# A change to a kernel

A Trainium2 kernel in Tile for eight cores. Each change is traced through the code before it is run; then its result is given, and at the end why.

## The inputs

From the reference program:

~~~python
D_MODEL = 1024
BATCH = 1
SEQ = 512
DEPTH = 1
NSA_HEADS = 8
NSA_KV_GROUPS = 2
NSA_HEAD_DIM = 64
CMP_LEN = 32
CMP_STRIDE = 16
CMP_HIDDEN = 256
SEL_BLOCK = 64
SEL_TOPK = 16
WINDOW = 512
MLA_HEADS = 8
MLA_NOPE = 64
MLA_ROPE = 32
MLA_V = 64
MLA_Q_RANK = 384
MLA_KV_RANK = 256
ROPE_THETA = 10000.0
D_FF = 4 * D_MODEL
Q_BLOCK = 128
EPS = 1e-6
FORCE_BONUS = 1000.0
NSA_HG = NSA_HEADS // NSA_KV_GROUPS
NSA_Q_DIM = NSA_HEADS * NSA_HEAD_DIM
NSA_KV_DIM = NSA_KV_GROUPS * NSA_HEAD_DIM
IN_SPLITS = (NSA_Q_DIM, NSA_KV_DIM, NSA_KV_DIM, NSA_KV_DIM, NSA_KV_DIM, NSA_KV_DIM, NSA_KV_DIM,
             3 * NSA_HEADS, MLA_Q_RANK, MLA_KV_RANK, MLA_ROPE, D_MODEL, D_MODEL)
IN_DIM = sum(IN_SPLITS)
kernel_name = 'hybrid_nsa_mla_gated_block'
_drawn_inputs = setup_float32
def setup_float32(seed: int = 0) -> dict:
    key = jax.random.key(0)
    ks = jax.random.split(key, 24)
    f32 = jnp.float32
    def nrm(k, shape, scale):
        return jax.random.normal(k, (DEPTH,) + shape, f32) * scale
    def gain(k, n):
        return 1.0 + 0.05 * jax.random.normal(k, (DEPTH, n), f32)
    dqk = MLA_NOPE + MLA_ROPE
    return {
        'x': jax.random.normal(ks[0], (BATCH, SEQ, D_MODEL), f32),
        'c': jax.random.normal(ks[1], (BATCH, D_MODEL), f32),
        'w_ada': nrm(ks[2], (D_MODEL, 6 * D_MODEL), 0.5 * D_MODEL ** -0.5),
        'b_ada': nrm(ks[3], (6 * D_MODEL,), 0.01),
        'g_mix': gain(ks[4], D_MODEL),
        'w_in': nrm(ks[5], (D_MODEL, IN_DIM), D_MODEL ** -0.5),
        'pe_ck': nrm(ks[6], (CMP_LEN, NSA_HEAD_DIM), 0.1),
        'w_ck1': nrm(ks[7], (CMP_LEN * NSA_HEAD_DIM, CMP_HIDDEN), (CMP_LEN * NSA_HEAD_DIM) ** -0.5),
        'w_ck2': nrm(ks[8], (CMP_HIDDEN, NSA_HEAD_DIM), CMP_HIDDEN ** -0.5),
        'pe_cv': nrm(ks[9], (CMP_LEN, NSA_HEAD_DIM), 0.1),
        'w_cv1': nrm(ks[10], (CMP_LEN * NSA_HEAD_DIM, CMP_HIDDEN), (CMP_LEN * NSA_HEAD_DIM) ** -0.5),
        'w_cv2': nrm(ks[11], (CMP_HIDDEN, NSA_HEAD_DIM), CMP_HIDDEN ** -0.5),
        'g_cq': gain(ks[12], MLA_Q_RANK),
        'w_uq': nrm(ks[13], (MLA_Q_RANK, MLA_HEADS * dqk), MLA_Q_RANK ** -0.5),
        'g_ckv': gain(ks[14], MLA_KV_RANK),
        'w_uk': nrm(ks[15], (MLA_KV_RANK, MLA_HEADS * MLA_NOPE), MLA_KV_RANK ** -0.5),
        'w_uv': nrm(ks[16], (MLA_KV_RANK, MLA_HEADS * MLA_V), MLA_KV_RANK ** -0.5),
        'w_o_nsa': nrm(ks[17], (NSA_Q_DIM, D_MODEL), NSA_Q_DIM ** -0.5),
        'w_o_mla': nrm(ks[18], (MLA_HEADS * MLA_V, D_MODEL), (MLA_HEADS * MLA_V) ** -0.5),
        'w_out': nrm(ks[19], (D_MODEL, D_MODEL), D_MODEL ** -0.5),
        'g_mlp': gain(ks[20], D_MODEL),
        'w_fc1': nrm(ks[21], (D_MODEL, D_FF), D_MODEL ** -0.5),
        'w_fc2': nrm(ks[22], (D_FF, D_MODEL), D_FF ** -0.5),
        'g_final': 1.0 + 0.05 * jax.random.normal(ks[23], (D_MODEL,), f32),
    }
def setup_float32(seed=0):
    import zlib
    import numpy as np
    out = dict(_drawn_inputs(seed))
    spreads = {}
    factors = {'b_ada': 3.367,
     'g_mix': 4.93,
     'pe_ck': 8.0,
     'w_ck1': 2.674,
     'pe_cv': 6.42,
     'g_cq': 8.0,
     'g_ckv': 8.0,
     'g_mlp': 3.844}
    for name, (base, spread) in spreads.items():
        noise = np.random.default_rng([zlib.crc32(name.encode()), seed]).standard_normal(out[name].shape)
        drawn = base * np.exp(spread * noise) if base else spread * noise
        out[name] = __import__('jax').numpy.asarray(drawn.astype(out[name].dtype))
    for name, factor in factors.items():
        out[name] = (out[name] * factor).astype(out[name].dtype)
    return out
def setup_inputs():
    return {k: jnp.asarray(v).astype(jnp.bfloat16) for k, v in setup_float32(0).items()}
~~~

## The kernel

This version passes the check below. Parts that the changes do not touch are left out, as marked.

~~~python
import numpy as np
from concourse import mybir, bass
RG = [list(range(8))]
ACT = mybir.ActivationFunctionType
ALU = mybir.AluOpType
AX = mybir.AxisListType
BF = mybir.dt.bfloat16
FH = mybir.dt.float16
F32 = mybir.dt.float32
EPS = 1e-6
BIG = 1e30
def input_shard_spec():
    a = ("core_a", "core_b", "hbm")
    b = ("core_b", "hbm")
    return {
        "c": (None, a),
        "w_ada": (None, a, None),
        "w_uq": (None, None, a),
        "w_uk": (None, None, a),
        "w_uv": (None, None, a),
        "w_ck1": (None, b, None),
        "w_cv1": (None, b, None),
# ... lines 23 to 30 left out
C_ONE, C_QM, C_SLOPE, C_VAL = 0, 8, 10, 11
NT = 12
H_MQ, H_BLK, H_FOLD, H_CE = 0, 128, 256, 320
NH = 352
# ... lines 35 to 37 left out
    core = np.zeros((8, 128, NT), np.float32)
# ... lines 39 to 64 left out
    return core, np.concatenate([h, c], 1).astype(f), w.astype(f), np.eye(128, dtype=f), j.astype(f)
def kernel(tc, ins, outs):
    nc = tc.nc
    V, A, P, T, SP = nc.vector, nc.scalar, nc.gpsimd, nc.tensor, nc.sync
# ... lines 69 to 77 left out
    with tc.sbuf_pool(name="sb", bufs=1) as sb, tc.sbuf_pool(name="rot", bufs=3) as rot, tc.psum_pool(name="ps", bufs=2) as ps:
        def S(shape, dt, name):
            return sb.tile(shape, dt, name=name)
        def PT(tag, shape=(128, 512), dt=F32):
            return ps.tile(list(shape), dt, tag=tag, name=tag)
# ... lines 83 to 86 left out
        x_sb = S([128, 4, 1024], BF, "x_sb")
        prm0 = S([64, 128], BF, "prm0")
        prm = S([48, 128], BF, "prm")
        core = S([128, NT], F32, "core")
# ... lines 91 to 93 left out
        jrow = S([1, 512], FH, "jrow")
        A.dma_start(out=adaw[:, 0:2048], in_=ins["w_ada"][0][:, 0:2048])
        A.dma_start(out=x_sb[:, 0], in_=x_tok[:, 0])
        SP.dma_start(out=i16[:], in_=i_t[:, :])
        SP.dma_start(out=ccol[:], in_=ins["c"][0].rearrange("(p o) -> p o", o=1))
        SP.dma_start(out=x_sb[:, 1], in_=x_tok[:, 1])
        SP.dma_start(out=x_sb[:, 2], in_=x_tok[:, 2])
        SP.dma_start(out=x_sb[:, 3], in_=x_tok[:, 3])
        for nm, lo, n in (("b_ada", 0, 48), ("g_mix", 48, 8), ("g_mlp", 56, 8)):
            P.dma_start(out=prm0[lo:lo + n, :], in_=ins[nm][0].rearrange("(c p) -> c p", p=128))
        AB = S([128, 8, 16], F32, "AB")
        AC = S([128, 8, 32], F32, "AC")
        L = S([128, 8, 512], FH, "L")
        LS = S([128, 8, 4], F32, "LS")
        KX = S([128, 2, 512], FH, "KX")
        VG = S([128, 8, 154], FH, "VG")
        HC = S([128, 8, 4, 31], FH, "HC")
        O = [S([128, 8, 256], BF, f"O{i}") for i in range(2)]
        Y = [S([128, 8, 256], BF, f"Y{i}") for i in range(2)]
        X2 = [S([128, 8, 256], BF, f"X2{i}") for i in range(2)]
        XS = S([128, 8, 4], F32, "XS")
        XF = S([128, 4, 128], BF, "XF")
        RS = [S([128, 8, 128], BF, f"RS{i}") for i in range(4)]
        OT = [S([128, 1024], BF, f"OT{i}") for i in range(4)]
        phalf = S([128, 8], F32, "phalf")
        V.memset(phalf[:], 0.5)
        epsc = S([128, 1], F32, "epsc")
        V.memset(epsc[:], EPS)
        mhalf = S([128, 8], F32, "mhalf")
# ... lines 123 to 133 left out
        with tc.collective(
            replica_groups=RG,
            shared_outs=[t[:] for t in (AB, AC, L, LS, KX, VG, HC, XS, XF, *O, *Y, *X2, *RS, *OT)],
            sems=24,
        ) as cc:
            sems = list(cc.sems)
            def exch(dst, src, repeat=None, rearrange=None, sizes=None):
                sm = sems.pop(0)
                inc = cc.remote_dma_broadcast_einops(dst, src, remote_sem=sm, repeat=repeat, rearrange=rearrange, sizes=sizes)
                cc.wait_inc(sm, inc, acquire=[dst])
            AG = "R p f -> S p R f"
            with tc.manual_schedule(engines={mybir.EngineType.PE, mybir.EngineType.Activation, mybir.EngineType.DVE, mybir.EngineType.SP}):
# ... lines 146 to 158 left out
                def warm(n, src):
                    wp = PT("m")
                    for i in range(n):
                        T.matmul(wp[:], lhsT=adaw[:, 0:128], rhs=src, start=True, stop=True)
# ... lines 163 to 183 left out
                def col(lo, n):
                    return win[:, :, bass.ds(lo, n)]
                def loads(gate, *pairs, eng=SP):
                    for o_, i_ in pairs:
                        d = eng.dma_start(out=o_, in_=i_)
                        tc.add_manual_dep(d.ins, gate.ins.name, mybir.DependencyInfo(mybir.DependencyClass.Sync, mybir.DependencyReason.DATA), reason="loads behind an exchange")
# ... lines 190 to 226 left out
                def sq_act(xi, acc_, n):
                    A.activation(out=xj[:, 0, 0:n], in_=xi, func=ACT.Square, accum_out=acc_)
                def sq_dve(xi, acc_, n):
                    V.scalar_tensor_tensor(out=xj[:, 1, 0:n], in0=xi, scalar=1.0, in1=xi, op0=ALU.mult, op1=ALU.mult, accum_out=acc_)
# ... lines 231 to 241 left out
                def diag_act(o_, sc):
                    A.activation(out=o_, in_=i16[:], func=ACT.Copy, scale=sc)
                def diag_dve(o_, sc):
                    V.tensor_scalar(out=o_, in0=i16[:], scalar1=sc, scalar2=None, op0=ALU.mult)
# ... lines 246 to 248 left out
                def make_h(k):
                    xp_ = PT("ab"[k % 2])
                    for tt in range(4):
                        T.matmul(xp_[:, tt * 128:(tt + 1) * 128], lhsT=x_sb[:, tt, k * 128:(k + 1) * 128], rhs=dx[:, tt], start=True, stop=True)
                    if k % 2 == 0:
                        V.tensor_scalar(out=hT[:, k], in0=xp_[:], scalar1=Amix[:, k:k + 1], scalar2=mod[:, k:k + 1], op0=ALU.mult, op1=ALU.add)
                    else:
                        A.activation(out=hT[:, k], in_=xp_[:], func=ACT.Identity, scale=Amix[:, k:k + 1], bias=mod[:, k:k + 1])
                def proj(pt, w):
                    return [lambda k=k: T.matmul(pt, lhsT=w(k), rhs=hT[:, k], start=(k == 0), stop=(k == 7)) for k in range(8)]
                def run(*lists):
                    n = max(len(l) for l in lists)
                    pos = [0] * len(lists)
                    for i in range(n):
                        for j, l in enumerate(lists):
                            while pos[j] < len(l) and pos[j] * n < (i + 1) * len(l):
                                l[pos[j]]()
                                pos[j] += 1
# ... lines 267 to 301 left out
                QZ = S([128, 512], FH, "QZ")
# ... lines 303 to 306 left out
                BJ = S([128, 512], F32, "BJ")
                A.activation(out=BJ[:], in_=bj[:], func=ACT.Copy, scale=core[:, C_SLOPE:C_SLOPE + 1])
                V.scalar_tensor_tensor(out=BJ[:, 384:512], in0=hc[:, H_MQ:H_MQ + 128], scalar=BIG, in1=BJ[:, 384:512], op0=ALU.mult, op1=ALU.add)
                BZ = S([128, 512], F32, "BZ")
# ... lines 311 to 322 left out
                VM = S([128, 4, 65], FH, "VM")
                P.memset(VM[:, :, 64:65], 1.0)
                VC = S([31, 65], FH, "VC")
                P.memset(VC[:, 64:65], 1.0)
                one24 = S([128, 3, 8], F32, "one24")
                for i in range(3):
                    P.tensor_copy(out=one24[:, i], in_=core[:, C_ONE:C_ONE + 8])
                pe16 = S([128, 8], FH, "pe16")
                V.tensor_copy(pe16[:], prmT[:, 64:72])
                zl = PT("c")
                run(proj(zl[:], lambda k: wl[:, k, :]))
                lat = S([128, 512], FH, "lat")
                sql = S([128, 512], BF, "sql")
                A.activation(out=sql[:], in_=zl[:], func=ACT.Square)
                A.activation(out=lat[:], in_=zl[:], func=ACT.Copy, scale=gvec[:, 0:1])
                ck2 = ins["w_ck2"][0].rearrange("(s p) d -> p s d", p=128)
                cv2 = ins["w_cv2"][0].rearrange("(s p) d -> p s d", p=128)
                def branch(q, k, v, nm, bias, dve_copies):
                    st = {}
                    nb = S([128, 4], F32, nm + "nb")
                    js, ps_, pt = {}, {}, {}
                    def smax(qt):
                        n = (qt + 1) * 128
                        s = PT("a")
                        T.matmul(s[:, 0:n], lhsT=q[:, qt * 128:n], rhs=k(0, n), start=True, stop=True)
                        j = js[qt] = rot.tile([128, 512], F32, tag="j", name="j", bufs=3)
                        V.tensor_tensor_reduce(out=j[:, 0:n], in0=s[:, 0:n], in1=bias[:, 384 - qt * 128:512], scale=1.0, scalar=3.0e38, op0=ALU.add, op1=ALU.min, accum_out=nb[:, qt:qt + 1])
                    def sexp(qt):
                        n = (qt + 1) * 128
                        p = ps_[qt] = rot.tile([128, 512], FH, tag="p", name="p", bufs=4)
                        A.activation(out=p[:, 0:n], in_=js[qt][:, 0:n], func=ACT.Exp, scale=-1.0, bias=nb[:, qt:qt + 1])
                    def turn(qt):
                        n = (qt + 1) * 128
                        tp = PT("b", dt=FH)
                        for kt in range(qt + 1):
                            T.transpose(tp[:, kt * 128:(kt + 1) * 128], ps_[qt][:, kt * 128:(kt + 1) * 128], i16[:])
                        t = pt[qt] = rot.tile([128, 512], FH, tag="pt", name="pt", bufs=5)
                        if qt in dve_copies:
                            V.tensor_copy(t[:, 0:n], tp[:, 0:n])
                        else:
                            A.activation(out=t[:, 0:n], in_=tp[:, 0:n], func=ACT.Copy)
                    def pv(qt):
                        if "o" not in st:
                            st["o"] = PT("c", (128, 4, 65))
                        for kt in range(qt + 1):
                            T.matmul(st["o"][:, qt], lhsT=pt[qt][:, kt * 128:(kt + 1) * 128], rhs=v(kt), start=(kt == 0), stop=(kt == qt))
                    def F(fn):
                        return [lambda i=i: fn(i) for i in range(4)]
                    return F(smax), F(sexp), F(turn), F(pv), st
                def vg(br):
                    return lambda kt: VG[:, bass.ds(pe_group + kt, 1), br * 65:br * 65 + 65].rearrange("p o d -> p (o d)")
                def norm(den, gcol, nm):
                    w = S([128, 4], F32, nm + "rw")
                    V.reciprocal(w[:], den)
                    if gcol is not None:
                        V.tensor_tensor(out=w[:], in0=w[:], in1=gate[:, :, gcol], op=ALU.mult)
                    return w
                def bc(w):
                    return w[:].unsqueeze(2).to_broadcast([128, 4, 64])
                QM = S([128, 512], FH, "QM")
                KM = S([128, 512], FH, "KM")
                o_tok = S([128, 4, 128], BF, "o_tok")
                acc = S([128, 4, 64], F32, "acc")
                gate = S([128, 4, 3], F32, "gate")
                s_max, s_exp, s_turn, s_pv, s_st = branch(QZ, lambda a, b: KX[:, 0, a:b], vg(0), "s", BJ, ())
                w_max, w_exp, w_turn, w_pv, w_st = branch(QZ, lambda a, b: KX[:, 1, a:b], vg(1), "w", BJ, ())
                m_max, m_exp, m_turn, m_pv, m_st = branch(QM, lambda a, b: KM[:, a:b], lambda kt: VM[:, kt], "m", BZ, (2, 3))
                zc = PT("c", (128, 248))
                zcm = [lambda k=k: T.matmul(zc[:], lhsT=wkc[:, k], rhs=hTf[:, bass.ds(pe_off + k * 512, 496)].rearrange("p (c e) -> p c e", e=16)[:, :, 0:8], start=(k == 0), stop=(k == 7)) for k in range(8)]
                s_max[0]()
                s_exp[0]()
                s_max[1]()
                zcm[0]()
# ... lines 396 to 408 left out
                lsum = S([128, 2, 4], F32, "lsum")
                V.tensor_reduce(out=lsum[:, 0], in_=LS[:, 0:3].rearrange("p r c -> p c r"), axis=AX.X, op=ALU.add)
                V.tensor_scalar(out=lsum[:, 0], in0=lsum[:, 0], scalar1=96.0 / 384, scalar2=96.0 * EPS, op0=ALU.mult, op1=ALU.add)
                V.tensor_reduce(out=lsum[:, 1], in_=LS[:, 3:5].rearrange("p r c -> p c r"), axis=AX.X, op=ALU.add)
# ... lines 413 to 451 left out
                gt24 = S([128, 4, 3, 8], F32, "gt24")
                V.tensor_tensor(out=gt24[:].rearrange("p t i h -> p t (i h)"), in0=VG[:, 0:4, 130:154], in1=one24[:].rearrange("p i h -> p (i h)").unsqueeze(1).to_broadcast([128, 4, 24]), op=ALU.mult)
                V.tensor_reduce(out=gate[:].rearrange("p t i -> p (t i)"), in_=gt24[:].rearrange("p t i h -> p (t i) h"), axis=AX.X, op=ALU.add)
                V.tensor_tensor(out=kab[64:128, :], in0=qk[64:128, :], in1=wt[64:128, 512:1024], op=ALU.mult)
                V.tensor_copy(uq[:, :, 96:112], uq[:, :, 80:96])
# ... lines 457 to 459 left out
                hpart = S([128, 4, 31], FH, "hpart")
                g_hid = V.tensor_tensor(out=hpart[:], in0=hidq[:, :, :, 0:31].rearrange("p k h c -> p (k h) c"), in1=hbias[:].unsqueeze(2).to_broadcast([128, 4, 31]), op=ALU.add)
                exch(HC[:], hpart[:], repeat="R p v f -> S p R v f")
                loads(
                    g_hid,
                    (adaw[:, 2048:4096], ins["w_ada"][0][:, 2048:4096]),
                    (adaw[:, 4096:6144], ins["w_ada"][0][:, 4096:6144]),
                    (wg[:, :, 0, :], col(pid * 128 + 1976, 128)),
                    (wg[:, :, 1, :], col(pid * 128 + 3000, 128)),
                    (xr[:], x_tok[:, :, bass.ds(pid * 128, 128)]),
                    (wo[0:64], ins["w_o_nsa"][0].rearrange("(s p) n -> p s n", p=64)),
                    (wo[64:128], ins["w_o_mla"][0].rearrange("(s p) n -> p s n", p=64)),
                    (wout[:], ins["w_out"][0].rearrange("(s p) n -> p s n", p=128)),
                    (w1[:, 0:2], w1v[:, 0:2]),
                    (w1[:, 2:4], w1v[:, 2:4]),
                    (w1[:, 4:6], w1v[:, 4:6]),
                    (w1[:, 6:8], w1v[:, 6:8]),
                )
                w_max[2]()
                w_exp[2]()
                rqp = PT("m")
                for tt in range(4):
                    T.matmul(rqp[:, tt * 128:(tt + 1) * 128], lhsT=rqk[:, 0, tt:tt + 1].to_broadcast([128, 128]), rhs=i16n[:], start=True, stop=True)
                tabq = S([128, 512], F32, "tabq")
                V.tensor_tensor(out=tabq[:], in0=rqp[:], in1=wt[:, 0:512], op=ALU.mult)
                qp, kp = PT("a"), PT("c")
                for s in range(3):
                    T.matmul(qp[:], lhsT=uq[:, s], rhs=L[:, s], start=(s == 0), stop=(s == 2))
                V.tensor_tensor(out=QM[:], in0=qp[:], in1=tabq[:], op=ALU.mult)
                rkp = PT("m")
                for tt in range(4):
                    T.matmul(rkp[0:64, tt * 128:(tt + 1) * 128], lhsT=rqk[:, 1, tt:tt + 1].to_broadcast([128, 64]), rhs=i16[:], start=True, stop=True)
                rkb = S([64, 512], F32, "rkb")
                A.activation(out=rkb[:], in_=rkp[0:64, :], func=ACT.Copy)
                for s in range(2):
                    T.matmul(kp[0:64, :], lhsT=ukv[:, s, 0:64], rhs=L[:, 3 + s], start=(s == 0), stop=(s == 1))
                V.tensor_tensor(out=KM[0:64, :], in0=kp[0:64, :], in1=rkb[:], op=ALU.mult)
                krf = PT("c")
                T.matmul(krf[64:128, :], lhsT=hc[64:128, H_FOLD:H_FOLD + 64], rhs=kab[64:128, :], start=True, stop=True)
                A.activation(out=KM[64:128, :], in_=krf[64:128, :], func=ACT.Copy)
                w_max[3]()
                w_exp[3]()
                w_turn[0]()
                w_turn[1]()
                vp = PT("m", (128, 4, 64))
                for tt in range(4):
                    for s in range(2):
                        T.matmul(vp[:, tt], lhsT=L[:, 3 + s, tt * 128:(tt + 1) * 128], rhs=ukv[:, s, 64:128], start=(s == 0), stop=(s == 1))
                V.tensor_tensor(out=VM[:, :, 0:64], in0=vp[:], in1=rqk[:, 1].unsqueeze(2).to_broadcast([128, 4, 64]), op=ALU.mult)
                m_max[0]()
                m_exp[0]()
                m_max[1]()
                m_exp[1]()
                run(s_pv)
                w_turn[2]()
                hsum = PT("m", (128, 4, 31))
                for i in range(4):
                    T.matmul(hsum[:].rearrange("p v c -> p (v c)"), lhsT=i16[:], rhs=HC[:, bass.ds(pe_group + i, 1)].rearrange("p o v c -> p (o v c)"), start=(i == 0), stop=(i == 3))
                hth = S([128, 4, 31], F32, "hth")
                A.activation(out=hth[:], in_=hsum[:], func=ACT.Tanh, scale=0.5)
                m_max[2]()
                w_turn[3]()
                hid = S([128, 4, 31], FH, "hid")
                V.scalar_tensor_tensor(out=hid[:], in0=hth[:], scalar=1.0, in1=hsum[:], op0=ALU.add, op1=ALU.mult)
                m_exp[2]()
                m_max[3]()
                m_turn[0]()
                ckp = PT("m", (128, 2, 64))
                for h2 in range(2):
                    T.matmul(ckp[:, 0, 0:31], lhsT=w2c[:, 0, h2], rhs=hid[:, h2], start=(h2 == 0), stop=(h2 == 1))
                for h2 in range(2):
                    T.matmul(ckp[0:31, 1, :], lhsT=hid[:, 2 + h2], rhs=w2c[:, 1, h2, 0:64], start=(h2 == 0), stop=(h2 == 1))
                KC = S([128, 31], FH, "KC")
                V.tensor_scalar(out=KC[:], in0=ckp[:, 0, 0:31], scalar1=0.5, scalar2=None, op0=ALU.mult)
                V.tensor_scalar(out=VC[:, 0:64], in0=ckp[0:31, 1, :], scalar1=0.5, scalar2=None, op0=ALU.mult)
                A.activation(out=gate[:], in_=gate[:], func=ACT.Tanh, scale=0.5)
                m_exp[3]()
                run(w_pv)
                m_turn[1]()
                cs = PT("m", (128, 4, 31))
                for qt in range(4):
                    T.matmul(cs[:, qt], lhsT=QZ[:, qt * 128:(qt + 1) * 128], rhs=KC[:], start=True, stop=True)
                csm = S([128, 4, 31], F32, "csm")
                V.tensor_tensor(out=csm[:], in0=cs[:], in1=cmb[:], op=ALU.add)
                cnb = S([128, 4], F32, "cnb")
                V.tensor_reduce(out=cnb[:], in_=csm[:], axis=AX.X, op=ALU.min)
                V.tensor_tensor(out=csm[:], in0=cnb[:].unsqueeze(2).to_broadcast([128, 4, 31]), in1=csm[:], op=ALU.subtract)
                V.tensor_scalar(out=gate[:], in0=gate[:], scalar1=0.5, scalar2=0.5, op0=ALU.mult, op1=ALU.add)
                m_turn[2]()
                cp = S([128, 4, 31], FH, "cp")
                A.activation(out=cp[:], in_=csm[:], func=ACT.Exp)
                sw = norm(s_st["o"][:, :, 64], 1, "s")
                V.tensor_tensor(out=acc[:], in0=s_st["o"][:, :, 0:64], in1=bc(sw), op=ALU.mult)
                m_turn[3]()
                ctp = PT("m", (31, 512))
                for qt in range(4):
                    T.matmul(ctp[:, qt * 128:(qt + 1) * 128], lhsT=cp[:, qt], rhs=i16[:], start=True, stop=True)
                cpt = S([31, 512], FH, "cpt")
                A.activation(out=cpt[:], in_=ctp[:], func=ACT.Copy)
                ww = norm(w_st["o"][:, :, 64], 2, "w")
                tmp = S([128, 4, 64], F32, "tmp")
                V.tensor_tensor(out=tmp[:], in0=w_st["o"][:, :, 0:64], in1=bc(ww), op=ALU.mult)
                V.tensor_tensor(out=acc[:], in0=acc[:], in1=tmp[:], op=ALU.add)
                zg0 = PT("a")
                pg0 = proj(zg0[:], lambda k: wg[:, k, 0])
                run(m_pv)
                pg0[0]()
                co = PT("a", (128, 4, 65))
                for qt in range(4):
                    T.matmul(co[:, qt], lhsT=cpt[:, qt * 128:(qt + 1) * 128], rhs=VC[:], start=True, stop=True)
                cw = norm(co[:, :, 64], 0, "c")
                V.tensor_tensor(out=cw[:, 0:1], in0=cw[:, 0:1], in1=core[:, C_VAL:C_VAL + 1], op=ALU.mult)
                tmc = S([128, 4, 64], F32, "tmc")
                V.tensor_tensor(out=tmc[:], in0=co[:, :, 0:64], in1=bc(cw), op=ALU.mult)
                V.tensor_tensor(out=o_tok[:, :, 0:64], in0=acc[:], in1=tmc[:], op=ALU.add)
                mw = norm(m_st["o"][:, :, 64], None, "m")
                for hf in range(2):
                    V.tensor_tensor(out=o_tok[:, 2 * hf:2 * hf + 2, 64:128], in0=m_st["o"][:, 2 * hf:2 * hf + 2, 0:64], in1=mw[:, 2 * hf:2 * hf + 2].unsqueeze(2).to_broadcast([128, 2, 64]), op=ALU.mult)
                pg0[1]()
                pg0[2]()
                pg0[3]()
                adap2 = PT("m", (128, 32))
                for b in range(32):
                    T.matmul(adap2[:, b:b + 1], lhsT=adaw[:, (b + 16) * 128:(b + 17) * 128], rhs=ccol[:], start=True, stop=True)
                ac_mine = S([128, 32], F32, "ac_mine")
                A.activation(out=ac_mine[:], in_=adap2[:], func=ACT.Copy)
                exch(AC[:], ac_mine[:], repeat=AG)
                pg0[4]()
                pg0[5]()
                for hf in range(2):
                    otp = PT("m", (128, 256), BF)
                    for t2 in range(2):
                        T.transpose(otp[:, t2 * 128:(t2 + 1) * 128], o_tok[:, 2 * hf + t2], ib[:])
                    om = S([128, 256], BF, f"om{hf}")
                    if hf == 0:
# ... lines 595 to 599 left out
                for tt in range(4):
                    T.transpose(xrp[:, tt * 128:(tt + 1) * 128], xr[:, tt], ib[:])
                pg0[6]()
                pg0[7]()
                zg1 = PT("b")
                run(proj(zg1[:], lambda k: wg[:, k, 1]))
                xrT = S([128, 512], BF, "xrT")
                A.activation(out=xrT[:], in_=xrp[:], func=ACT.Copy)
                A.activation(out=tg[:, 0], in_=zg0[:], func=ACT.Tanh, scale=0.5)
                A.activation(out=tg[:, 1], in_=zg1[:], func=ACT.Tanh, scale=0.5)
                A.activation(out=expd[:], in_=phalf[:, 0:1], func=ACT.Sqrt)
                loads(
                    g_o,
                    (w2[:, 0:1], w2v[:, 0:1]),
                    (w2[:, 1:2], w2v[:, 1:2]),
                    (w2[:, 2:3], w2v[:, 2:3]),
                )
                V.tensor_reduce(out=mod[:, 16:48], in_=AC[:].rearrange("p r c -> p c r"), axis=AX.X, op=ALU.add)
                V.tensor_tensor(out=mod[:, 16:48], in0=mod[:, 16:48], in1=prmT[:, 16:48], op=ALU.add)
                modh = S([128, 24], FH, "modh")
                V.tensor_copy(modh[:], mod[:, 24:48])
                gta = S([128, 1], F32, "gta")
                gj = S([128, 8], F32, "gj")
                V.scalar_tensor_tensor(out=gj[:], in0=mod[:, 16:24], scalar=0.5, in1=core[:, C_ONE:C_ONE + 8], op0=ALU.mult, op1=ALU.mult, accum_out=gta[:])
                Amlp = S([128, 8], F32, "Amlp")
                V.scalar_tensor_tensor(out=Amlp[:], in0=mod[:, 32:40], scalar=1.0, in1=prmT[:, 56:64], op0=ALU.add, op1=ALU.mult)
                Aown = S([128, 1], F32, "Aown")
                V.scalar_tensor_tensor(out=gj[:], in0=Amlp[:], scalar=1.0, in1=core[:, C_ONE:C_ONE + 8], op0=ALU.mult, op1=ALU.mult, accum_out=Aown[:])
                gtaA = S([128, 1], F32, "gtaA")
                V.tensor_tensor(out=gtaA[:], in0=gta[:], in1=Aown[:], op=ALU.mult)
                gfw = S([128, 8, 16], F32, "gfw")
                V.tensor_copy(gfw[:], prmT[:, 104:112].unsqueeze(2).to_broadcast([128, 8, 16]))
                xrA = BJ
                V.tensor_scalar(out=xrA[:], in0=xrT[:], scalar1=Aown[:, 0:1], scalar2=None, op0=ALU.mult)
# ... lines 634 to 636 left out
                for hf in range(2):
# ... lines 638 to 641 left out
                    t1 = rot.tile([128, 256], FH, tag="t1", name="t1", bufs=2)
                    t2 = rot.tile([128, 256], FH, tag="t2", name="t2", bufs=2)
                    V.scalar_tensor_tensor(out=t1[:], in0=tg[:, 0, hs[hf]], scalar=1.0, in1=pa[:], op0=ALU.add, op1=ALU.mult)
                    V.scalar_tensor_tensor(out=t2[:], in0=tg[:, 1, hs[hf]], scalar=1.0, in1=pb[:], op0=ALU.add, op1=ALU.mult)
                    g_y = V.tensor_tensor(out=y_mine[:, hs[hf]], in0=t1[:], in1=t2[:], op=ALU.add)
                    exch(Y[hf][:], y_mine[:, hs[hf]], repeat=AG)
                gtr = S([128, 1024], FH, "gtr")
                for i in range(2):
                    gtp = PT("c")
                    for k in range(4):
                        T.matmul(gtp[:, k * 128:(k + 1) * 128], lhsT=modh[:, 16 + 4 * i + k:17 + 4 * i + k].to_broadcast([128, 128]), rhs=i16[:], start=True, stop=True)
                    A.activation(out=gtr[:, 512 * i:512 * i + 512], in_=gtp[:], func=ACT.Copy)
                gF = S([128, 128], F32, "gF")
                gfp = PT("m", (128, 128))
                T.matmul(gfp[:], lhsT=gfw[:].rearrange("p c a -> p (c a)"), rhs=i32[:], start=True, stop=True)
                A.activation(out=gF[:], in_=gfp[:], func=ACT.Copy)
                loads(
                    g_y,
                    (w2[:, 3:4], w2v[:, 3:4]),
                )
                bcp = PT("m", (128, 4))
                for m in range(4):
                    for k in range(8):
                        T.matmul(bcp[:, m:m + 1], lhsT=w1[:, k, m * 128:(m + 1) * 128], rhs=modh[:, k:k + 1], start=(k == 0), stop=(k == 7))
                bcol = S([128, 4], F32, "bcol")
                A.activation(out=bcol[:], in_=bcp[:], func=ACT.Copy)
# ... lines 668 to 671 left out
                for hf in range(2):
                    xp = PT("a", (128, 256))
                    for s in range(8):
                        T.matmul(xp[:], lhsT=wout[:, s], rhs=Y[hf][:, s], start=(s == 0), stop=(s == 7))
                    V.scalar_tensor_tensor(out=x2s[:, hs[hf]], in0=xp[:], scalar=gtaA[:, 0:1], in1=xrA[:, hs[hf]], op0=ALU.mult, op1=ALU.add)
                    exch(X2[hf][:], x2s[:, hs[hf]], repeat=AG)
                    V.scalar_tensor_tensor(out=x2_mine[:, hs[hf]], in0=xp[:], scalar=gta[:, 0:1], in1=xrT[:, hs[hf]], op0=ALU.mult, op1=ALU.add)
                    A.activation(out=sq2[:, hs[hf]], in_=x2_mine[:, hs[hf]], func=ACT.Square)
                warm(4, hT[:, 0])
# ... lines 681 to 683 left out
                V.tensor_copy(xs_mine[:], sp2[:])
                exch(XS[:], xs_mine[:], repeat=AG)
                xtp2 = PT("m", (128, 4, 128), BF)
                for tt in range(4):
                    T.transpose(xtp2[:, tt], x2_mine[:, tt * 128:(tt + 1) * 128], ib[:])
                xf_mine = S([128, 4, 128], BF, "xf_mine")
                V.tensor_copy(xf_mine[:], xtp2[:])
                exch(XF[:], xf_mine[:], rearrange="R (S a) t e -> S (R a) t e")
                f = S([128, 4, 512], BF, "f")
                ms2 = S([128, 4], F32, "ms2")
                std2 = S([128, 4], FH, "std2")
                sbc = S([128, 512], F32, "sbc")
                rinv = S([128, 4], F32, "rinv")
                def stats():
                    V.tensor_reduce(out=ms2[:], in_=XS[:].rearrange("p r c -> p c r"), axis=AX.X, op=ALU.add)
                    V.tensor_scalar(out=ms2[:], in0=ms2[:], scalar1=1.0 / 1024, scalar2=EPS, op0=ALU.mult, op1=ALU.add)
                    A.activation(out=std2[:], in_=ms2[:], func=ACT.Sqrt)
                    srp = PT("m")
                    for tt in range(4):
                        T.matmul(srp[:, tt * 128:(tt + 1) * 128], lhsT=std2[:, tt:tt + 1].to_broadcast([128, 128]), rhs=i16[:], start=True, stop=True)
                    A.activation(out=sbc[:], in_=srp[:], func=ACT.Copy)
                    V.reciprocal(rinv[:], ms2[:])
                def fc1_main(hf, m, u):
                    for k in range(8):
                        T.matmul(u[:, hs[hf]], lhsT=w1[:, k, m * 128:(m + 1) * 128], rhs=X2[hf][:, k], start=(k == 0 and hf == 0), stop=(k == 7 and hf == 1), skip_group_check=True)
                def fc1_end(m, u):
                    uv = rot.tile([128, 512], F32, tag="j", name="j", bufs=3)
                    V.scalar_tensor_tensor(out=uv[:], in0=sbc[:], scalar=bcol[:, m:m + 1], in1=u[:], op0=ALU.mult, op1=ALU.add)
                    if m < 3:
                        ur = rot.tile([128, 512], BF, tag="ur", name="ur", bufs=2)
                        A.activation(out=ur[:], in_=uv[:], func=ACT.Relu)
                        A.activation(out=f[:, m], in_=ur[:], func=ACT.Square)
                    else:
                        V.scalar_tensor_tensor(out=f[:, m], in0=uv[:], scalar=0.0, in1=uv[:], op0=ALU.max, op1=ALU.mult)
                parts = {}
                def fc2_mm(tt, h2, fp, ms):
                    for m in ms:
                        T.matmul(fp[:], lhsT=f[:, m, tt * 128:(tt + 1) * 128], rhs=w2[:, m, h2 * 512:(h2 + 1) * 512], start=(m == 0), stop=(m == 3))
                def fc2_close(tt, h2, fp):
                    if h2 == 0:
                        parts[tt] = rot.tile([128, 1024], BF, tag="part", name="part", bufs=4)
                    part = parts[tt]
                    V.scalar_tensor_tensor(out=part[:, h2 * 512:(h2 + 1) * 512], in0=fp[:], scalar=rinv[:, tt:tt + 1], in1=gtr[:, h2 * 512:(h2 + 1) * 512], op0=ALU.mult, op1=ALU.mult)
                    if tt == 3:
                        exch(RS[tt][64 * h2:64 * h2 + 64], part[:, h2 * 512:(h2 + 1) * 512], rearrange="R (S a) (c e) -> S (c a) R e", sizes=dict(e=128, a=16))
                    elif h2 == 1:
                        exch(RS[tt][:], part[:], rearrange="R (S a) (c e) -> S (c a) R e", sizes=dict(e=128, a=16))
                def fc2(tt, h2):
                    fp = PT("cm"[tt % 2])
                    fc2_mm(tt, h2, fp, range(4))
                    fc2_close(tt, h2, fp)
                sms, s3s = {}, {}
                def final_sum(tt):
                    sm = PT("ab"[tt % 2], (128, 128))
                    T.matmul(sm[:], lhsT=ib[:], rhs=XF[:, tt], start=True, stop=False)
                    for r in range(8):
                        T.matmul(sm[:], lhsT=ib[:], rhs=RS[tt][:, r], start=False, stop=(r == 7))
                    j3 = rot.tile([128, 128], F32, tag="j3", name="j3")
                    s3 = rot.tile([128, 1], F32, tag="s3", name="s3", bufs=4)
                    A.activation(out=j3[:], in_=sm[:], func=ACT.Square, accum_out=s3[:])
                    sms[tt], s3s[tt] = sm, s3
                def final_out(tt):
                    s3p = PT("ba"[tt % 2], (128, 1))
                    T.matmul(s3p[:], lhsT=blk[:], rhs=s3s[tt][:], start=True, stop=True)
                    r3 = rot.tile([128, 1], F32, tag="r3", name="r3")
                    A.activation(out=r3[:], in_=s3p[:], func=ACT.Sqrt, scale=1.0 / 1024, bias=epsc[:, 0:1])
                    V.reciprocal(r3[:], r3[:])
                    xo = rot.tile([128, 128], BF, tag="xo", name="xo", bufs=4)
                    V.scalar_tensor_tensor(out=xo[:], in0=sms[tt][:], scalar=r3[:, 0:1], in1=gF[:], op0=ALU.mult, op1=ALU.mult)
                    exch(OT[tt][:], xo[:], repeat="R (c a) e -> S (R a) (c e)", sizes=dict(a=16))
                    SP.dma_start(out=out[tt * 128:(tt + 1) * 128, :], in_=OT[tt][:])
# ... lines 755 to 786 left out
~~~

## The check

Each version is built for the chip and then run in the instruction-level simulator with its race detector on. The run must end, and the outputs must be finite and agree with the reference within bounds. A version can fail by a data race, a semaphore race, a deadlock, NaN or inf, wrong values, a read of memory that it has not written, or a refusal by the build. The simulator fills memory that was never written with NaN and refuses most reads of bytes that still belong to an earlier tile. Tile gives a tile its slot at its first write; tiles of one tag take their slots in the order in which the code first writes them, while other ready work may be reordered; a deadlock over slots is found when the kernel is built. The race detector takes semaphore waits and drains, with what follows from them, as order. Queue order serves between TensorE's matmuls and transposes, except in the row-tile case below; on another engine it does not order a compute instruction's write after an earlier compute instruction's read, whatever the distance. It also counts as data races, when nothing orders them, two engines on one PSUM bank and 32-partition quadrant, reads included; two matmuls from different row tiles of one tiling mode into one bank and quadrant; and two Pool instructions in which different Q7 cores both read or both write the same 16 partitions, the cores being counted from each operand's start partition. A wait on an engine's compute instruction covers its earlier compute instructions. Most reads of SBUF or PSUM bytes last written under another tensor's name are refused, padding included.

## Change 1, to the kernel above

~~~diff
--- before.py
+++ after.py
@@ -373,10 +373,11 @@
                     return lambda kt: VG[:, bass.ds(pe_group + kt, 1), br * 65:br * 65 + 65].rearrange("p o d -> p (o d)")
                 def norm(den, gcol, nm):
                     w = S([128, 4], F32, nm + "rw")
-                    V.reciprocal(w[:], den)
-                    if gcol is not None:
-                        V.tensor_tensor(out=w[:], in0=w[:], in1=gate[:, :, gcol], op=ALU.mult)
+                    V.tensor_tensor(out=w[:], in0=gate[:, :, gcol], in1=den, op=ALU.divide)
                     return w
+                def add_branch(o, w, dst):
+                    for qt in range(4):
+                        V.scalar_tensor_tensor(out=dst[:, qt, 0:64], in0=o[:, qt, 0:64], scalar=w[:, qt:qt + 1], in1=acc[:, qt], op0=ALU.mult, op1=ALU.add)
                 def bc(w):
                     return w[:].unsqueeze(2).to_broadcast([128, 4, 64])
                 QM = S([128, 512], FH, "QM")
@@ -386,7 +387,7 @@
                 gate = S([128, 4, 3], F32, "gate")
                 s_max, s_exp, s_turn, s_pv, s_st = branch(QZ, lambda a, b: KX[:, 0, a:b], vg(0), "s", BJ, ())
                 w_max, w_exp, w_turn, w_pv, w_st = branch(QZ, lambda a, b: KX[:, 1, a:b], vg(1), "w", BJ, ())
-                m_max, m_exp, m_turn, m_pv, m_st = branch(QM, lambda a, b: KM[:, a:b], lambda kt: VM[:, kt], "m", BZ, (2, 3))
+                m_max, m_exp, m_turn, m_pv, m_st = branch(QM, lambda a, b: KM[:, a:b], lambda kt: VM[:, kt], "m", BZ, ())
                 zc = PT("c", (128, 248))
                 zcm = [lambda k=k: T.matmul(zc[:], lhsT=wkc[:, k], rhs=hTf[:, bass.ds(pe_off + k * 512, 496)].rearrange("p (c e) -> p c e", e=16)[:, :, 0:8], start=(k == 0), stop=(k == 7)) for k in range(8)]
                 s_max[0]()
@@ -469,7 +470,6 @@
                     (xr[:], x_tok[:, :, bass.ds(pid * 128, 128)]),
                     (wo[0:64], ins["w_o_nsa"][0].rearrange("(s p) n -> p s n", p=64)),
                     (wo[64:128], ins["w_o_mla"][0].rearrange("(s p) n -> p s n", p=64)),
-                    (wout[:], ins["w_out"][0].rearrange("(s p) n -> p s n", p=128)),
                     (w1[:, 0:2], w1v[:, 0:2]),
                     (w1[:, 2:4], w1v[:, 2:4]),
                     (w1[:, 4:6], w1v[:, 4:6]),
@@ -497,33 +497,37 @@
                 krf = PT("c")
                 T.matmul(krf[64:128, :], lhsT=hc[64:128, H_FOLD:H_FOLD + 64], rhs=kab[64:128, :], start=True, stop=True)
                 A.activation(out=KM[64:128, :], in_=krf[64:128, :], func=ACT.Copy)
+                A.activation(out=gate[:], in_=gate[:], func=ACT.Tanh, scale=0.5)
                 w_max[3]()
                 w_exp[3]()
+                V.tensor_scalar(out=gate[:], in0=gate[:], scalar1=0.5, scalar2=0.5, op0=ALU.mult, op1=ALU.add)
+                V.tensor_tensor(out=gate[:, 0, 0:1], in0=gate[:, 0, 0:1], in1=core[:, C_VAL:C_VAL + 1], op=ALU.mult)
                 w_turn[0]()
                 w_turn[1]()
                 vp = PT("m", (128, 4, 64))
                 for tt in range(4):
                     for s in range(2):
                         T.matmul(vp[:, tt], lhsT=L[:, 3 + s, tt * 128:(tt + 1) * 128], rhs=ukv[:, s, 64:128], start=(s == 0), stop=(s == 1))
-                V.tensor_tensor(out=VM[:, :, 0:64], in0=vp[:], in1=rqk[:, 1].unsqueeze(2).to_broadcast([128, 4, 64]), op=ALU.mult)
                 m_max[0]()
+                m_max[1]()
                 m_exp[0]()
-                m_max[1]()
+                m_max[2]()
+                w_turn[2]()
                 m_exp[1]()
-                run(s_pv)
-                w_turn[2]()
+                m_max[3]()
                 hsum = PT("m", (128, 4, 31))
                 for i in range(4):
                     T.matmul(hsum[:].rearrange("p v c -> p (v c)"), lhsT=i16[:], rhs=HC[:, bass.ds(pe_group + i, 1)].rearrange("p o v c -> p (o v c)"), start=(i == 0), stop=(i == 3))
                 hth = S([128, 4, 31], F32, "hth")
                 A.activation(out=hth[:], in_=hsum[:], func=ACT.Tanh, scale=0.5)
-                m_max[2]()
+                m_exp[2]()
                 w_turn[3]()
+                run(s_pv)
+                V.tensor_tensor(out=VM[:, :, 0:64], in0=vp[:], in1=rqk[:, 1].unsqueeze(2).to_broadcast([128, 4, 64]), op=ALU.mult)
                 hid = S([128, 4, 31], FH, "hid")
                 V.scalar_tensor_tensor(out=hid[:], in0=hth[:], scalar=1.0, in1=hsum[:], op0=ALU.add, op1=ALU.mult)
-                m_exp[2]()
-                m_max[3]()
                 m_turn[0]()
+                m_exp[3]()
                 ckp = PT("m", (128, 2, 64))
                 for h2 in range(2):
                     T.matmul(ckp[:, 0, 0:31], lhsT=w2c[:, 0, h2], rhs=hid[:, h2], start=(h2 == 0), stop=(h2 == 1))
@@ -532,10 +536,10 @@
                 KC = S([128, 31], FH, "KC")
                 V.tensor_scalar(out=KC[:], in0=ckp[:, 0, 0:31], scalar1=0.5, scalar2=None, op0=ALU.mult)
                 V.tensor_scalar(out=VC[:, 0:64], in0=ckp[0:31, 1, :], scalar1=0.5, scalar2=None, op0=ALU.mult)
-                A.activation(out=gate[:], in_=gate[:], func=ACT.Tanh, scale=0.5)
-                m_exp[3]()
-                run(w_pv)
+                sw = norm(s_st["o"][:, :, 64], 1, "s")
+                V.tensor_tensor(out=acc[:], in0=s_st["o"][:, :, 0:64], in1=bc(sw), op=ALU.mult)
                 m_turn[1]()
+                m_turn[2]()
                 cs = PT("m", (128, 4, 31))
                 for qt in range(4):
                     T.matmul(cs[:, qt], lhsT=QZ[:, qt * 128:(qt + 1) * 128], rhs=KC[:], start=True, stop=True)
@@ -544,39 +548,32 @@
                 cnb = S([128, 4], F32, "cnb")
                 V.tensor_reduce(out=cnb[:], in_=csm[:], axis=AX.X, op=ALU.min)
                 V.tensor_tensor(out=csm[:], in0=cnb[:].unsqueeze(2).to_broadcast([128, 4, 31]), in1=csm[:], op=ALU.subtract)
-                V.tensor_scalar(out=gate[:], in0=gate[:], scalar1=0.5, scalar2=0.5, op0=ALU.mult, op1=ALU.add)
-                m_turn[2]()
+                run(w_pv)
+                zg0 = PT("a")
+                pg0 = proj(zg0[:], lambda k: wg[:, k, 0])
+                pg0[0]()
                 cp = S([128, 4, 31], FH, "cp")
                 A.activation(out=cp[:], in_=csm[:], func=ACT.Exp)
-                sw = norm(s_st["o"][:, :, 64], 1, "s")
-                V.tensor_tensor(out=acc[:], in0=s_st["o"][:, :, 0:64], in1=bc(sw), op=ALU.mult)
                 m_turn[3]()
+                pg0[1]()
                 ctp = PT("m", (31, 512))
                 for qt in range(4):
                     T.matmul(ctp[:, qt * 128:(qt + 1) * 128], lhsT=cp[:, qt], rhs=i16[:], start=True, stop=True)
                 cpt = S([31, 512], FH, "cpt")
                 A.activation(out=cpt[:], in_=ctp[:], func=ACT.Copy)
                 ww = norm(w_st["o"][:, :, 64], 2, "w")
-                tmp = S([128, 4, 64], F32, "tmp")
-                V.tensor_tensor(out=tmp[:], in0=w_st["o"][:, :, 0:64], in1=bc(ww), op=ALU.mult)
-                V.tensor_tensor(out=acc[:], in0=acc[:], in1=tmp[:], op=ALU.add)
-                zg0 = PT("a")
-                pg0 = proj(zg0[:], lambda k: wg[:, k, 0])
+                add_branch(w_st["o"], ww, acc)
+                pg0[2]()
                 run(m_pv)
-                pg0[0]()
                 co = PT("a", (128, 4, 65))
                 for qt in range(4):
                     T.matmul(co[:, qt], lhsT=cpt[:, qt * 128:(qt + 1) * 128], rhs=VC[:], start=True, stop=True)
                 cw = norm(co[:, :, 64], 0, "c")
-                V.tensor_tensor(out=cw[:, 0:1], in0=cw[:, 0:1], in1=core[:, C_VAL:C_VAL + 1], op=ALU.mult)
-                tmc = S([128, 4, 64], F32, "tmc")
-                V.tensor_tensor(out=tmc[:], in0=co[:, :, 0:64], in1=bc(cw), op=ALU.mult)
-                V.tensor_tensor(out=o_tok[:, :, 0:64], in0=acc[:], in1=tmc[:], op=ALU.add)
-                mw = norm(m_st["o"][:, :, 64], None, "m")
+                add_branch(co, cw, o_tok)
+                mw = S([128, 4], F32, "mrw")
+                V.reciprocal(mw[:], m_st["o"][:, :, 64])
                 for hf in range(2):
                     V.tensor_tensor(out=o_tok[:, 2 * hf:2 * hf + 2, 64:128], in0=m_st["o"][:, 2 * hf:2 * hf + 2, 0:64], in1=mw[:, 2 * hf:2 * hf + 2].unsqueeze(2).to_broadcast([128, 2, 64]), op=ALU.mult)
-                pg0[1]()
-                pg0[2]()
                 pg0[3]()
                 adap2 = PT("m", (128, 32))
                 for b in range(32):
@@ -610,9 +607,8 @@
                 A.activation(out=expd[:], in_=phalf[:, 0:1], func=ACT.Sqrt)
                 loads(
                     g_o,
+                    (wout[:], ins["w_out"][0].rearrange("(s p) n -> p s n", p=128)),
                     (w2[:, 0:1], w2v[:, 0:1]),
-                    (w2[:, 1:2], w2v[:, 1:2]),
-                    (w2[:, 2:3], w2v[:, 2:3]),
                 )
                 V.tensor_reduce(out=mod[:, 16:48], in_=AC[:].rearrange("p r c -> p c r"), axis=AX.X, op=ALU.add)
                 V.tensor_tensor(out=mod[:, 16:48], in0=mod[:, 16:48], in1=prmT[:, 16:48], op=ALU.add)
@@ -655,10 +651,6 @@
                 gfp = PT("m", (128, 128))
                 T.matmul(gfp[:], lhsT=gfw[:].rearrange("p c a -> p (c a)"), rhs=i32[:], start=True, stop=True)
                 A.activation(out=gF[:], in_=gfp[:], func=ACT.Copy)
-                loads(
-                    g_y,
-                    (w2[:, 3:4], w2v[:, 3:4]),
-                )
                 bcp = PT("m", (128, 4))
                 for m in range(4):
                     for k in range(8):
@@ -687,8 +679,14 @@
                 for tt in range(4):
                     T.transpose(xtp2[:, tt], x2_mine[:, tt * 128:(tt + 1) * 128], ib[:])
                 xf_mine = S([128, 4, 128], BF, "xf_mine")
-                V.tensor_copy(xf_mine[:], xtp2[:])
+                g_xf = V.tensor_copy(xf_mine[:], xtp2[:])
                 exch(XF[:], xf_mine[:], rearrange="R (S a) t e -> S (R a) t e")
+                loads(
+                    g_xf,
+                    (w2[:, 1:2], w2v[:, 1:2]),
+                    (w2[:, 2:3], w2v[:, 2:3]),
+                    (w2[:, 3:4], w2v[:, 3:4]),
+                )
                 f = S([128, 4, 512], BF, "f")
                 ms2 = S([128, 4], F32, "ms2")
                 std2 = S([128, 4], FH, "std2")
~~~

### Trace

1. Hunks in order.
- `norm` becomes one `V.tensor_tensor(... in0=gate[:, :, gcol], in1=den, op=ALU.divide)`. `add_branch` is new: four `scalar_tensor_tensor` into `dst[:, qt, 0:64]`, reading PSUM `o`, `w` and `acc`.
- The "m" branch gets `dve_copies` `()` in place of `(2, 3)`, so its `pt` copies go to ACT.
- The `wout` load leaves the list behind `g_hid`.
- The tanh, the affine step and the `C_VAL` product on `gate` move up to `w_max[3]`. The VM write moves down, `run(s_pv)` moves behind `w_turn[3]`, and the `m_max`/`m_exp` calls are reordered. Tags: a, b, c, m, j, p, pt.
- `sw` and `acc` move up, `m_turn[2]` moves up, and `run(w_pv)` moves down.
- `zg0` (tag a) and `pg0[0..2]` are interleaved earlier. `tmp` and `tmc` are gone, and `mrw` is allocated by hand.
- Loads: `wout` and `w2` 0 go behind `g_o`; `w2` 1 to 3 go behind the new `g_xf`; the list behind `g_y` is gone.

2. `norm`. In `w = gate / den`, `den` is column 64 of a PSUM tile and `gate` is in SBUF. The Trainium skill's PSUM page allows a VectorE instruction at most one tensor input from PSUM, and there is one here. The denominators are sums of exps through the ones column of VG, VM or VC, as before. `add_branch` has `o` in PSUM, `acc` in SBUF and `w` as a `[128, 1]` pointer scalar: again one PSUM tensor. With `dst=acc`, each output element coincides exactly with its input element. Legal.

3. `gate`. Its writer is the `tensor_reduce` from `gt24`, printed earlier. ACT tanh follows, then the affine step on DVE, then `gate[:, 0, 0:1]` times `C_VAL`. That last index is query tile 0, gate column 0, the factor formerly applied to `cw[:, 0:1]`. Algebraically the same value; Tile orders the cross-engine steps. Closed.

4. Tag m, two slots. The order is rqp, rkp, vp, hsum, ckp, cs, ctp. vp takes rqp's slot, read by `tabq`; hsum takes rkp's, read by `rkb`; ckp takes vp's, read by the moved VM write, which stands before ckp. Does the late VM write hold anything else? Its first consumer is `m_pv`, which comes later. Closed by `run(m_pv)` standing after it.

5. Tag j, three slots. `w_max[3]`, m0 and m1 fill three; m2 takes w3's slot (`w_exp[3]` comes earlier); m3 takes m0's and waits for `m_exp[0]`, which is written before it. By itself acceptable, provided ACT reaches `m_exp[0]`.

6. Tag p, four slots. m0 takes w0's slot after `w_turn[0]`, m1 takes w1's, m2 takes w2's after `w_turn[2]`, and m3 takes w3's after `w_turn[3]`. Each reader is written before the writer that needs its slot.

7. Tag pt, five slots: `t = pt[qt] = rot.tile(... tag="pt", bufs=5)`. Its readers are the `pv` matmuls only. `run(s_pv)` needs all of `pt[0..3]`, and no printed line between hunks calls `s_turn`, so the four `s_turn` calls lie in the left-out lines ahead. They hold four slots. `w_turn[0]` takes the fifth. `w_turn[1]` is the sixth tile. Which reader frees a slot for it? Either an `s_pv` matmul, or `w_pv[0]`, which is later still. So the ACT copy of `w_turn[1]` waits for `s_pv[0]` on PE.

8. Before the change, was that wait already there? Yes. PE then went through the `w_turn[1]` transposes, `vp`, `m_max[0]` and `m_max[1]`, and reached `run(s_pv)` with nothing needing the blocked copy: the two scores take tag a slots that DVE frees, and DVE's j slots for them are those of `w_max[1]` and `w_max[2]`, whose exps precede `w_turn[0]`. So it resolved.

9. After the change the PE order is: `w_turn[0]` transposes, `w_turn[1]` transposes, vp, m_max 0, 1, 2, `w_turn[2]` transposes, m_max 3, hsum, `w_turn[3]` transposes, then `s_pv[0]`. The ACT order is: copy of `w_turn[0]`, copy of `w_turn[1]`, `m_exp[0]`, copy of `w_turn[2]`, `m_exp[1]`, hth, `m_exp[2]`, copy of `w_turn[3]`. These copies are on ACT because the "w" branch has `dve_copies` `()`.

10. Tag b, two slots, `tp = PT("b", dt=FH)`. Call them b0 and b1.
- `w_turn[0]` transposes into b0; its copy takes the fifth pt slot and frees b0.
- `w_turn[1]` transposes into b1; its copy is blocked on pt (step 7), so b1 stays held.
- m_max 0 to 2 on PE pass. m2's score needs m0's tag a slot, which DVE frees. m2's j slot comes from w3, and `w_exp[3]` is ahead of the blocked copy.
- `w_turn[2]` transposes into b0, which is free.
- m_max 3 on PE takes m1's freed tag a slot. On DVE it waits for `m_exp[0]`, behind the blocked copy, but PE does not need it. hsum takes rkp's slot and passes.
- `w_turn[3]` is the fourth tile of the run and needs a b slot. b0 is held until the copy of `w_turn[2]`, itself behind the copy of `w_turn[1]` on ACT; b1 is held by `w_turn[1]`. PE stops here.

11. The cycle: the `w_turn[3]` transposes (PE) wait for a b slot. That slot is freed by the ACT copy of `w_turn[1]` at the earliest. That copy waits for a pt slot, freed by `s_pv[0]`. `s_pv[0]` is on PE behind the `w_turn[3]` transposes. Could PE run `s_pv[0]` first? The block sits under `tc.manual_schedule` naming PE, Activation, DVE and SP, so these engines keep the written order; the TensorE page likewise keeps matmuls in program order. Could an `s_pv` have been issued earlier in the left-out lines? `run(s_pv)` issues all four groups, each with its own `start`, so an earlier one would be a duplicate. The cycle stands on every timing.

12. Remaining places. Tag c: kp, krf, s "o", w "o", m "o"; m "o" needs s "o" free, and the moved `acc` product releases it before `run(m_pv)`. Tag a: `zg0` then `co` take the two slots, and `zg0` is read later by tanh. Both acceptable.

13. Loads. `wout` behind `g_o` is still written before its matmuls on Y. The `w2` parts are written before `fc2`, in code order. Dropping the `g_y` list moves its load, `w2` 3, to the list behind `g_xf`. No semaphore of `exch` changes: the calls and their order are the same.

14. Weighing: operands, values and loads close. The one fault is the slot cycle over pt (five) and b (two), caused by `run(s_pv)` moving behind `w_turn[2]` and `w_turn[3]`. It does not depend on timing, and a slot deadlock is found when the kernel is built, ahead of any simulated value. The forecast is a deadlock.

Verdict before the run: it deadlocks (chance of passing: 4 in 100).

### Result

The version deadlocked.

~~~text
concourse.bass_interp.DeadlockException: Deadlock detected!
Tile pt_614 (needed by I-615, InstActivation from kernel.py::363) is waiting for a slot of tag 'pt' (without tag= or offset=, a tile's tag is its name) of pool 'rot' (bufs=5); all of that tag's slots are held by pt_478, pt_490, pt_532, pt_541, pt_609.
Tile j_649 (needed by I-650, InstCustomDveAnt from kernel.py::349) is waiting for a slot of tag 'j' (without tag= or offset=, a tile's tag is its name) of pool 'rot' (bufs=3); all of that tag's slots are held by j_627, j_631, j_637.
Tile b_660 (needed by I-661, InstMatmult from kernel.py::358) is waiting for a slot of tag 'b' (without tag= or offset=, a tile's tag is its name) of pool 'ps' (bufs=2); all of that tag's slots are held by b_611, b_639.
If the tiles on a line above must be live at the same time, raise bufs= for their tag or give some of them another tag.
Core 0, ins I-634, InstActivation from kernel.py::353 deadlocked waiting for instruction I-615, InstActivation from kernel.py::363 to start in instruction I-634
Core 0, ins I-644, InstActivation from kernel.py::363 deadlocked waiting for instruction I-615, InstActivation from kernel.py::363 to start in instruction I-644
Core 0, ins I-644, InstActivation from kernel.py::363 deadlocked waiting for instruction I-634, InstActivation from kernel.py::353 to start in instruction I-644
Core 0, ins I-646, InstActivation from kernel.py::353 deadlocked waiting for instruction I-644, InstActivation from kernel.py::363 to start in instruction I-646
Core 0, ins I-646, InstActivation from kernel.py::353 deadlocked waiting for instruction I-634, InstActivation from kernel.py::353 to start in instruction I-646
Core 0, ins I-657, InstActivation from kernel.py::522 deadlocked waiting for instruction I-646, InstActivation from kernel.py::353 to start in instruction I-657
[cut]
~~~

## Trying a fix

Step 11 found this cycle. pt_614 is the copy of `w_turn[1]` (I-615); pt_609 is `w_turn[0]`, the other four holders the s tiles. b_660 is `w_turn[3]`, standing before `run(s_pv)`; b_611 and b_639 are `w_turn[1]` and `w_turn[2]`. `run(s_pv)` must precede `w_turn[3]`. The message is cut.

~~~diff
--- before.py
+++ after.py
@@ -522,6 +522,6 @@
                 A.activation(out=hth[:], in_=hsum[:], func=ACT.Tanh, scale=0.5)
                 m_exp[2]()
+                run(s_pv)
                 w_turn[3]()
-                run(s_pv)
                 V.tensor_tensor(out=VM[:, :, 0:64], in0=vp[:], in1=rqk[:, 1].unsqueeze(2).to_broadcast([128, 4, 64]), op=ALU.mult)
                 hid = S([128, 4, 31], FH, "hid")
~~~

PE reaches `s_pv` without the blocked copy, and its four groups free the pt slots for w1, w2, w3 and m0. The copies then free tag b. A second wait remains: m1's copy needs `w_pv[0]`, but PE gets there, since `m_turn[2]` uses the b slot freed by m0's copy and `cs` needs no later ACT result. The moved loads and the new divide are the remaining, smaller risks. Chance of passing: 86 in 100.

The patched version stopped with an error in the simulator.

~~~text
concourse.bass_interp.WorkerFailure: Worker process crashed during simulation: 1 (exit code 1), 2 (exit code 1), 3 (exit code 1), 4 (exit code 1), 6 (exit code 1), 7 (exit code 1), 8 (exit code 1)
Worker 1 raised NotImplementedError: DVE TensorTensor out=[dt.float32@srw_695_set:[[4, 128], [1, 4]]] in=[dt.float32@gate_403_set+1:[[12, 128], [3, 4]], dt.float32@c_660_set+64:[[260, 128], [65, 4]]] op=AluOpType.divide  update:S[DVE_88]+=2 layer=timed_kernel: divide has no VectorE implementation on trn2 (neuron-cc rejects it); use GpSimd
(The other workers' errors are in this exception's `raised`, and on stderr.)
~~~

### A second try, on top of the first

The first fault is gone: the build now passes the slots and the simulator runs instructions, so the swap held. It hid another fault. Worker 1 stops at a DVE TensorTensor writing `srw` from `gate` with step 3 and from tile c, offset 64, with step 65: this is `norm(s_st["o"][:, :, 64], 1, "s")`, the first call of `norm`. The change replaced the reciprocal and product there by one `V.tensor_tensor` with `op=ALU.divide`, which VectorE on trn2 lacks. The message offers GpSimd, but the denominator lies in PSUM, which GpSimd cannot access. The repair must form gate over denominator on VectorE: `V.reciprocal` out of PSUM into `w`, then a product with `gate`. Inside `norm` that also cures the `ww` and `cw` calls; no other printed line divides. The earlier gate arithmetic and `add_branch` stay.

~~~diff
--- before.py
+++ after.py
@@ -374,5 +374,6 @@
                 def norm(den, gcol, nm):
                     w = S([128, 4], F32, nm + "rw")
-                    V.tensor_tensor(out=w[:], in0=gate[:, :, gcol], in1=den, op=ALU.divide)
+                    V.reciprocal(w[:], den)
+                    V.tensor_tensor(out=w[:], in0=w[:], in1=gate[:, :, gcol], op=ALU.mult)
                     return w
                 def add_branch(o, w, dst):
~~~

Both operations already served in the passing kernel on the same operands, and `mrw` uses the same reciprocal. The `C_VAL` factor already sits in `gate`, so the product carries it. No tile, slot or exchange is added. What remains untested is everything after `srw`: the four fused additions in `add_branch`, with one PSUM tensor each, and the loads moved behind `g_o` and `g_xf`. Both read as sound, though left-out lines hold some of the buffers. Chance of passing: 90 in 100.

The patched version passed the check.

The run confirms both patches together under the check, not on a chip: the order closes the slot cycle, and reciprocal plus product replaces the divide. They cure both faults and give up the place of `run(s_pv)` behind `w_turn[3]` and the single instruction in `norm`. The first try's "must precede `w_turn[3]`" holds only for these slot counts; more `pt` slots would also do. The second try's "must form gate over denominator on VectorE" is too strict: after the reciprocal out of PSUM, `w` and `gate` both lie in SBUF, so the product could go to GpSimd. No hunk is proven alone.

## Why change 1 failed

The deciding rule is that a tile takes a slot only when its holder's last reader is done, while manually scheduled engines keep the written order; it comes from the code and the message. Before the change, `run(s_pv)` stood ahead of `w_turn[2]`, so PE reached the readers while the copy of `w_turn[1]` waited.

The runs showed a second fault: VectorE on trn2 has no divide in `tensor_tensor`. That rule comes from the simulator's message, which adds that neuron-cc rejects the instruction. The former `norm` kept to a reciprocal and a product, and so did not meet it.

On a chip. The build stops while the instructions are being ordered, so no program exists and nothing reaches a chip.

The trace in hindsight. The forecast of a deadlock was right, by the true cause. Steps 7, 9, 10 and 11 decided it and hold. Step 7 placed the four `s_turn` calls in left-out lines; the four earlier `pt` names in the message bear that out. Step 2 closed "Legal" after counting PSUM inputs and checking that `dst` and `acc` coincide, and did not ask whether VectorE has `ALU.divide`; the first try's run shows that it does not. Step 14's "The one fault" falls with it, and so does its finding that the operands close. The first try's forecast named the divide as a smaller risk, and that risk came true. The loads of step 13 and tag `c` of step 12 raised no fault in the patched version.

To carry over. When a change moves a block of readers later on an in-order engine, count the slots of the tag it frees against the tiles written before it, and then check whether the engine must first pass any wait that the blocked write holds up, here one for a slot of another tag. When a change brings in a new operation, ask first whether the engine has it, and only then whether its operands are legal.
